# A change to a kernel

A Trainium2 kernel in raw Bass. Each change is traced through the code before it is run; then its result is given, and at the end why.

## The inputs

From the reference program:

~~~python
D_MODEL = 1024
BATCH = 1
SEQ = 512
DEPTH = 1
DEC_BATCH = 1
DEC_SEQ = 2048
PAST_LEN = 128
GRID_W = 64
GLA_HEADS = 4
GLA_DK = 64
GLA_DV = 128
GLA_LOWRANK = 16
GLA_TAU = 16.0
GLA_CHUNK = 64
NA_HEADS = 8
NA_DH = 64
NA_WIN_R = 8
NA_WIN_C = 16
NA_QBLOCK_C = 16
NA_BAND_C = 32
MIX_W = GLA_HEADS * GLA_DV + NA_HEADS * NA_DH
D_FF = 2816
CONV_W = 3
LN_EPS = 1e-5
RMS_EPS = 1e-6
DEEPNORM_ALPHA = (2.0 * DEPTH) ** 0.25
DEEPNORM_BETA = (8.0 * DEPTH) ** -0.25
IN_SIZES = (GLA_HEADS * GLA_DK, GLA_HEADS * GLA_DK, GLA_HEADS * GLA_DV, GLA_HEADS * GLA_DV,
            2 * GLA_LOWRANK, NA_HEADS * NA_DH, NA_HEADS * NA_DH, NA_HEADS * NA_DH)
IN_W = sum(IN_SIZES)
kernel_name = 'hymba_gla_natten_deepnorm_encoder'
_drawn_inputs = setup_inputs
def setup_inputs(seed: int = 0) -> dict:
    key = jax.random.key(seed)
    ks = jax.random.split(key, 24)
    nrm = lambda k, shape, scale: jax.random.normal(k, shape, jnp.float32) * scale
    gain = lambda k, shape: 1.0 + 0.02 * jax.random.normal(k, shape, jnp.float32)
    return {
        'x_prompt': nrm(ks[0], (BATCH, SEQ, D_MODEL), 1.0),
        'x_sample': nrm(ks[1], (DEC_BATCH, DEC_SEQ, D_MODEL), 1.0),
        'ln_in_g': gain(ks[2], (D_MODEL,)),
        'ln_in_b': nrm(ks[3], (D_MODEL,), 0.02),
        'w_in': nrm(ks[4], (DEPTH, D_MODEL, IN_W), D_MODEL ** -0.5),
        'gla_gate_w_fwd': nrm(ks[5], (DEPTH, GLA_LOWRANK, GLA_HEADS * GLA_DK), GLA_LOWRANK ** -0.5),
        'gla_gate_b_fwd': nrm(ks[6], (DEPTH, GLA_HEADS * GLA_DK), 0.1),
        'gla_gate_w_bwd': nrm(ks[7], (DEPTH, GLA_LOWRANK, GLA_HEADS * GLA_DK), GLA_LOWRANK ** -0.5),
        'gla_gate_b_bwd': nrm(ks[8], (DEPTH, GLA_HEADS * GLA_DK), 0.1),
        'gla_norm_g': gain(ks[9], (DEPTH, GLA_DV)),
        'na_rpb': nrm(ks[10], (DEPTH, NA_HEADS, 2 * NA_WIN_R - 1, 2 * NA_WIN_C - 1), 0.1),
        'w_out': nrm(ks[11], (DEPTH, MIX_W, D_MODEL), DEEPNORM_BETA * MIX_W ** -0.5),
        'ln1_g': gain(ks[12], (DEPTH, D_MODEL)),
        'ln1_b': nrm(ks[13], (DEPTH, D_MODEL), 0.02),
        'w_up': nrm(ks[14], (DEPTH, D_MODEL, 2 * D_FF), D_MODEL ** -0.5),
        'conv_w': nrm(ks[15], (DEPTH, CONV_W, 2 * D_FF), CONV_W ** -0.5),
        'conv_b': nrm(ks[16], (DEPTH, 2 * D_FF), 0.02),
        'w_down': nrm(ks[17], (DEPTH, D_FF, D_MODEL), DEEPNORM_BETA * D_FF ** -0.5),
        'ln2_g': gain(ks[18], (DEPTH, D_MODEL)),
        'ln2_b': nrm(ks[19], (DEPTH, D_MODEL), 0.02),
    }
def setup_inputs(seed=0):
    import zlib
    import numpy as np
    out = dict(_drawn_inputs(seed))
    spreads = {}
    factors = {'gla_gate_w_fwd': 3.559,
     'gla_gate_b_fwd': 8.0,
     'gla_gate_w_bwd': 3.74,
     'gla_gate_b_bwd': 8.0,
     'gla_norm_g': 8.0,
     'na_rpb': 8.0,
     'ln1_g': 2.77,
     'conv_b': 6.759,
     'ln2_g': 8.43,
     'ln2_b': 8.253,
     'ln1_b': 6.307}
    for name, (base, spread) in spreads.items():
        noise = np.random.default_rng([zlib.crc32(name.encode()), seed]).standard_normal(out[name].shape)
        drawn = base * np.exp(spread * noise) if base else spread * noise
        out[name] = __import__('jax').numpy.asarray(drawn.astype(out[name].dtype))
    for name, factor in factors.items():
        out[name] = (out[name] * factor).astype(out[name].dtype)
    return out
~~~

## The kernel

This version passes the check below. Parts that the changes do not touch are left out, as marked.

~~~python
from contextlib import ExitStack
import concourse.bass as bass
from concourse import mybir
import numpy as np
ALU = mybir.AluOpType
ACT = mybir.ActivationFunctionType
F32 = mybir.dt.float32
F32R = mybir.dt.float32r
I32 = mybir.dt.int32
AX_X = mybir.AxisListType.X
P = 128
D = 1024
KC = D // P
T_PROMPT, T_SAMPLE = 512, 2048
TOK = T_PROMPT + T_SAMPLE
BLK = 512
NBLK = TOK // BLK
TPB = BLK // P
NT = TOK // P
GLA_H, DK, DV, LOWRANK, TAU, CHUNK = 4, 64, 128, 16, 16.0, 64
# ... lines 21 to 29 left out
UNITS = 4
def by_blocks(eng, n, body):
    with eng.Fori(0, n - 1) as b:
# ... lines 33 to 36 left out
def hold(eng, sem, value):
    eng.wait_ge(sem, value)
    eng.nop(nofuse=True)
# ... lines 40 to 44 left out
class Store:
# ... lines 46 to 48 left out
    def sb(self, name, shape, dt=F32):
        return self.ctx.enter_context(self.nc.sbuf_tensor(f"{self.stage}_{name}", shape, dt))
    def ps(self, name, shape, dt=F32):
        return self.ctx.enter_context(self.nc.psum_tensor(f"{self.stage}_{name}", shape, dt))
    def sem(self, name):
        if self.cleared:
            return self.nc.alloc_semaphore(name=f"{self.stage}_{name}")
        self.sems.append(self.ctx.enter_context(self.nc.semaphore(f"{self.stage}_{name}")))
        return self.sems[-1]
    def pool_dma_sem(self, name):
        return self.ctx.enter_context(self.nc.semaphore(f"{self.stage}_{name}"))
    def start(self):
        with self.nc.Block() as block:
            @block.sync
            def _(sp):
                for sem in self.sems:
                    sp.sem_inc(sem, START)
NPASS = 4
PER_PASS = NBLK * KC
NSTEP = NPASS * PER_PASS
QK, VG01, VG23, NV = range(NPASS)
VG_BLOCKS = range(VG01 * NBLK, NV * NBLK)
VG_W = 2 * P
XRING, WRING, RAWS, TILES = 6, 10, 3, 8
TURN_AHEAD, LOAD_AHEAD = 3, 5
# ... lines 74 to 90 stand in the diff
        return [s + by for s in steps]
    def before(steps, n):
        return sum(s < n for s in steps)
    def upto(steps, n):
        return sum(s <= n for s in steps)
# ... lines 96 to 117 stand in the diff
        st = Store(nc, ctx, "front", cleared=True)
        ident = st.sb("ident", [P, P])
        xr = st.sb("xr", [P, XRING, 2, BLK], F32R)
        w = st.sb("w", [P, WRING, 2, BLK], F32R)
        raw = st.sb("raw", [P, RAWS, BLK])
        region = st.sb("region", [P, TILES, D])
        flat = region[:].rearrange("p t d -> p (t d)")
        gains = st.sb("gains", [P, 2, D])
        lr_raw, lrw = st.sb("lr_raw", [P, KC, 2 * LOWRANK]), st.sb("lrw", [P, KC, 4 * LOWRANK], F32R)
        out_lr = st.sb("out_lr", [4 * LOWRANK, BLK])
        out = st.sb("out", [P, UNITS, BLK])
        reset = st.sb("reset", [P, BLK])
        stats, agg = st.sb("stats", [P, TILES, 2, 6]), st.sb("agg", [P, TILES, 2])
        std, rstd = (st.sb(n, [P, TILES]) for n in ("std", "rstd"))
        eps, rms_eps = st.sb("eps", [P, 1]), st.sb("rms_eps", [P, 1])
        wg, bg = st.sb("wg", [4 * LOWRANK, GLA_H, P]), st.sb("bg", [P, GLA_H])
# ... lines 134 to 163 left out
        turned, x_hi, x_lo = st.sem("turned"), st.sem("x_hi"), st.sem("x_lo")
        xt_stored = [st.sem(f"xt_stored_{i}") for i in range(XRING)]
        xt_in = [st.sem(f"xt_in_{i}") for i in range(XRING)]
        w_in = [st.sem(f"w_in_{i}") for i in range(RAWS)]
        w_hi, w_lo = st.sem("w_hi"), st.sem("w_lo")
        lrw_hi, lrw_lo = st.sem("lrw_hi"), st.sem("lrw_lo")
        stepped, acc_done = st.sem("stepped"), st.sem("acc_done")
        copied = [st.sem(f"copied_{u}") for u in range(UNITS)]
        gated, gate_gained = st.sem("gated"), st.sem("gate_gained")
        out_stored = [st.sem(f"out_stored_{u}") for u in range(UNITS)]
        lr_done, lr_copied, lr_stored = st.sem("lr_done"), st.sem("lr_copied"), st.sem("lr_stored")
        lr_in, qk_in, v_in = ([st.sem(f"{n}_{i}") for i in range(2)] for n in ("lr_in", "qk_in", "v_in"))
        z_done, z_copied, soft_step = st.sem("z_done"), st.sem("z_copied"), st.sem("soft_step")
        la_done, cum_done, rest_done = st.sem("la_done"), st.sem("cum_done"), st.sem("rest_done")
        exp_done = st.sem("exp_done")
        k_end_done, k_in_done, q_in_done = st.sem("k_end_done"), st.sem("k_in_done"), st.sem("q_in_done")
        k_turned, k_tok_done, u_done = st.sem("k_turned"), st.sem("k_tok_done"), st.sem("u_done")
        u_fwd, u_bwd = st.sem("u_fwd"), st.sem("u_bwd")
        fwd_step, bwd_step = ([st.sem(f"{n}_{i}") for i in range(2)] for n in ("fwd_step", "bwd_step"))
        rep_done = st.sem("rep_done")
        kq_stored = [st.sem(f"kq_stored_{i}") for i in range(2)]
        okq_in, ov_in, og_in = ([st.sem(f"{n}_{i}") for i in range(2)] for n in ("okq_in", "ov_in", "og_in"))
        a_done, a_masked, o_done = st.sem("a_done"), st.sem("a_masked"), st.sem("o_done")
        squared, o_rooted, o_inverted, normed = (st.sem(n) for n in ("squared", "o_rooted", "o_inverted", "normed"))
        o_turned, o_hi, o_lo = st.sem("o_turned"), st.sem("o_hi"), st.sem("o_lo")
        mix_stored = [st.sem(f"mix_stored_{i}") for i in range(2)]
        block = ctx.enter_context(nc.Block())
        NIN, NOUT = len(ins), len(outs)
        LAST_OUT = max(out_step) + 10
        STEPS = max(NSTEP + TAIL, LAST_OUT + 1)
        def need(eng, sem, value):
            if value > 0:
                eng.wait_ge(sem, value)
        def stored_by(blk):
# ... lines 198 to 203 stand in the diff
        def w_place_free(eng, m):
            if m >= WRING:
                p, kc = divmod(m - WRING, KC)
                eng.wait_ge(stepped, p * PER_PASS + PER_PASS - KC + kc + 1)
        def splits_at(n):
            return [m for m in range(NPASS * KC) if max(split_step(m), -1) == n]
        def is_kc(n, kc):
            return 0 <= n < NSTEP and n % KC == kc
        def ready_tile(eng, T):
            eng.wait_ge(gained, 2 * (T + 1))
        def lanes(direction):
            return slice(0, DK) if direction == 0 else slice(DK, P)
        def tok_rows(b, t):
            return slice(b * BLK + t * P, b * BLK + (t + 1) * P)
        def cols(b):
            return slice(b * BLK, (b + 1) * BLK)
        @block.sync
        def _(sp):
# ... lines 222 to 225 left out
                sp.dma_start(region[:, T % TILES, :], x[T * P:(T + 1) * P, :]).then_inc(x_in[T % TILES], 16)
            def store_xln(T):
                ready_tile(sp, T)
                sp.dma_start(xln[T * P:(T + 1) * P, :], region[:, T % TILES, :]).then_inc(xln_stored[T % TILES], 16)
            def load_w(m):
                if m >= RAWS:
                    sp.wait_ge(w_lo, m - RAWS + 1)
                sp.dma_start(raw[:, m % RAWS, :], w_pass[m // KC, m % KC]).then_inc(w_in[m % RAWS], 16)
            def store_xt(m):
                sp.wait_ge(x_lo, m + 1)
                sp.dma_start(xt_s[m // KC, m % KC], xr[:, m % XRING].bitcast(F32)).then_inc(xt_stored[m % XRING], 16)
            def load_xt(n):
                m = n % PER_PASS
                if n - XRING < PER_PASS:
                    sp.wait_ge(xt_stored[(n - XRING) % XRING], 16 * ((n - XRING) // XRING + 1))
# ... lines 241 to 249 stand in the diff
                        sp.wait_ge(copied[u], blk + 1)
                        sp.dma_start(tok_v[tok_rows(b, u), pair], out[:, u, 0:VG_W]).then_inc(out_stored[u], 16)
                    for u in range(UNITS):
                        sp.wait_ge(gate_gained, VG_BLOCKS.index(blk) * UNITS + u + 1)
                        sp.dma_start(tok_g[tok_rows(b, u), pair], out[:, u, VG_W:]).then_inc(out_stored[u], 16)
                    return
                for u in range(UNITS):
                    sp.wait_ge(copied[u], blk + 1)
                    dst = qk_s[u, :, cols(b)] if p == QK else tok_nv[tok_rows(b, u), :]
                    sp.dma_start(dst, out[:, u, :]).then_inc(out_stored[u], 16)
            def copy_bias(a, side):
                src = rpb_pad[side::2, ROWS_U - 1 - a:ROWS_U - 1 - a + BIAS_ROWS, :].rearrange("h (o r) x -> h o (r x)", o=1)
# ... lines 262 to 269 stand in the diff
            def load_lr(i):
                b = ins[i][1]
                if i >= 2:
                    sp.wait_ge(z_done, i - 1)
                sp.wait_ge(lr_stored, 16 * (b + 1))
                sp.dma_start(lr[:, i % 2, :], lr_s[:, cols(b)]).then_inc(lr_in[i % 2], 16)
            def load_qk(i):
                h, b = ins[i]
                if i >= 2:
                    sp.wait_ge(k_end_done, i - 1)
                    sp.wait_ge(k_in_done, i - 1)
                    sp.wait_ge(q_in_done, i - 1)
                sp.wait_ge(out_stored[h], 16 * (QK * NBLK + b + 1))
                for d in range(2):
                    sp.dma_start(k[lanes(d), i % 2, :], qk_s[h, DK:P, cols(b)]).then_inc(qk_in[i % 2], 16)
                    sp.dma_start(q[lanes(d), i % 2, :], qk_s[h, 0:DK, cols(b)]).then_inc(qk_in[i % 2], 16)
            def token_major(src, h, b):
                return src[cols(b), h * DV:(h + 1) * DV].rearrange("(t p) d -> p t d", p=P)
            def load_v(i):
                h, b = ins[i]
# ... lines 290 to 293 left out
            def store_kq(i):
                h, b = ins[i]
# ... lines 296 to 298 left out
            def load_out(j):
                h, b = outs[j]
                i = in_no[h, b]
                if j >= 2:
                    sp.wait_ge(o_done, j - 1)
# ... lines 304 to 312 left out
            def store_mix(j):
                h, b = outs[j]
# ... lines 315 to 334 left out
            for n in range(STEPS):
# ... lines 336 to 348 left out
                    if b + 1 < NBLK and kc in (5, 6):
                        for t in (2 * (kc - 5), 2 * (kc - 5) + 1):
                            store_xln((b + 1) * TPB + t)
                    if b + 2 < NBLK and kc in (5, 6):
                        for t in (2 * (kc - 5), 2 * (kc - 5) + 1):
                            load_x((b + 2) * TPB + t)
                if n and n % KC == 0 and n <= NSTEP:
                    store_out(n // KC - 1)
                    if n <= PER_PASS:
                        store_lr(n // KC - 1)
                for i in at(shifted(in_step, -3), n):
                    load_lr(i)
                for i in at(in_step, n):
                    load_qk(i)
                for i in at(shifted(in_step, 4), n):
# ... lines 364 to 372 stand in the diff
            for u in range(UNITS):
                sp.wait_ge(out_stored[u], 16 * stored_by(NPASS * NBLK))
            sp.wait_ge(rep_done, 32 * ROWS_U)
            for i in range(TILES):
                sp.wait_ge(xln_stored[i], 16 * len(range(i, NT, TILES)))
            for i in range(2):
                sp.wait_ge(mix_stored[i], 32 * len(range(i, NOUT, 2)))
        @block.gpsimd
        def _(pool):
            def gain_gate(blk, u):
                tile = out[:, u, VG_W:].rearrange("p (h d) -> p h d", d=DV)
                wide = norm_gain[:].rearrange("p (h d) -> p h d", h=1).to_broadcast([P, 2, DV])
                pool.wait_ge(gated, VG_BLOCKS.index(blk) * UNITS + u + 1)
                pool.tensor_tensor(tile, tile, wide, ALU.mult).then_inc(gate_gained, 1)
            def scale_keys(i):
# ... lines 388 to 393 left out
            for n in range(STEPS):
                p, b, kc = n // PER_PASS, n % PER_PASS // KC, n % KC
                if p in (VG01, VG23) and kc == KC - 1:
# ... lines 397 to 401 left out
        def _(act):
# ... lines 403 to 413 left out
            def slice_hi(m):
                act.wait_ge(turned, m + 1)
                if m >= XRING:
                    act.wait_ge(stepped, m - XRING + 1)
                    act.wait_ge(xt_stored[m % XRING], 16 * (m // XRING))
                act.activation(xr[:, m % XRING, 0, :], bank[:, m % 2, :], ACT.Copy).then_inc(x_hi, 1)
            def evict(n, u):
                blk = n // KC
                if u < UNITS - 1:
                    act.wait_ge(acc_done, blk * (UNITS - 1) + u + 1)
                else:
                    act.wait_ge(stepped, n + 1)
                need(act, out_stored[u], 16 * stored_by(blk))
                if blk in VG_BLOCKS:
# ... lines 428 to 431 left out
                act.wait_ge(lr_done, b + 1)
                need(act, lr_stored, 16 * b)
                act.activation(out_lr[:], bank[0:4 * LOWRANK, 2, :], ACT.Copy).then_inc(lr_copied, 1)
            def softplus(i):
                h, s = ins[i][0], i % 2
                act.wait_ge(z_done, i + 1)
                need(act, k_turned, i - 1)
                act.activation(z[:, s, :], ps_z, ACT.Identity, bias=bg[:, h:h + 1]).then_inc(z_copied, 1)
                act.wait_ge(z_copied, i + 1)
                need(act, q_in_done, i - 1)
                act.activation(e[:, s, :], z[:, s, :], ACT.Abs).then_inc(soft_step, 1)
                act.wait_ge(soft_step, 3 * i + 1)
                act.activation(e[:, s, :], e[:, s, :], ACT.Exp, scale=-1.0).then_inc(soft_step, 1)
                act.wait_ge(soft_step, 3 * i + 2)
                act.activation(e[:, s, :], e[:, s, :], ACT.Ln, bias=1.0).then_inc(soft_step, 1)
# ... lines 447 to 455 stand in the diff
                               scale=1.0 / TAU).then_inc(exp_done, 1)
                act.activation(decay[DK:P, h % 2, chunks], e[DK:P, s, 0::CHUNK], ACT.Exp,
                               scale=1.0 / TAU).then_inc(exp_done, 1)
                need(act, kq_stored[s], 16 * (i // 2))
                act.activation(kq[:, s, 0, :], e[:, s, :], ACT.Exp, scale=-1.0 / TAU).then_inc(exp_done, 1)
                act.activation(kq[:, s, 1, :], e[:, s, :], ACT.Exp, scale=1.0 / TAU).then_inc(exp_done, 1)
            def copy_keys(i):
                act.wait_ge(k_turned, i + 1)
                if i >= 2:
                    act.wait_ge(u_done, 2 * (i - 1))
# ... lines 466 to 473 stand in the diff
                    act.wait_ge(u_done, 2 * i + half + 1)
                    first = b * CPB + half + 1
                    count = GT - 1 if half and first - 1 + CPB - 2 in [c1 - 1 for _, c1 in SEQS] else GT
                    act.activation(state[h % 2][0:DK, first:first + 2 * count - 1:2, :],
                                   ps_u[0:DK, half, 0:count * DV].rearrange("p (t d) -> p t d", d=DV),
                                   ACT.Copy).then_inc(u_fwd, 1)
            def squares(j):
                act.wait_ge(o_done, j + 1)
                need(act, o_inverted, j)
                for t in range(GT):
                    ins_ = act.activation(square[:, t, :], ps_o[:, t * DV:(t + 1) * DV], ACT.Square,
                                          accum_out=ss[:, t:t + 1])
                ins_.then_inc(squared, 1)
                act.wait_ge(squared, j + 1)
                need(act, normed, j)
# ... lines 489 to 497 left out
            for n in range(-1, STEPS):
# ... lines 499 to 520 left out
                for i in at(copy_at, n):
# ... lines 522 to 528 left out
                for j in at(hi_at, n):
                    out_hi(j)
                for j in at(root_at, n):
                    squares(j)
        @block.vector
        def _(dve):
# ... lines 535 to 560 left out
            def slice_lo(m):
                dve.wait_ge(x_hi, m + 1)
                dve.tensor_tensor(xr[:, m % XRING, 1, :], bank[:, m % 2, :], xr[:, m % XRING, 0, :].bitcast(F32),
                                  ALU.subtract).then_inc(x_lo, 1)
            def evict(n, u):
                blk = n // KC
                if blk in VG_BLOCKS:
                    dve.wait_ge(gated, VG_BLOCKS.index(blk) * UNITS + u + 1)
                else:
                    dve.wait_ge(acc_done, blk * (UNITS - 1) + u + 1)
                need(dve, out_stored[u], 16 * stored_by(blk))
                width = VG_W if blk in VG_BLOCKS else BLK
                dve.tensor_copy(out[:, u, 0:width], acc[:, u, 0:width]).then_inc(copied[u], 1)
            def cumulate(i):
# ... lines 575 to 580 left out
                dve.tensor_tensor_scan(e[DK:P, s, ::-1], reset[DK:P, :], z[DK:P, s, ::-1], 0.0,
                                       ALU.mult, ALU.add).then_inc(cum_done, 1)
                dve.wait_ge(cum_done, 2 * (i + 1))
                for d, end in ((0, CHUNK - 1), (1, 0)):
                    by_chunk = e[lanes(d), s, :].rearrange("p (c i) -> p c i", i=CHUNK)
                    whole = by_chunk[:, :, end:end + 1].to_broadcast([DK, CPB, CHUNK])
                    dve.tensor_tensor(z[lanes(d), s, :].rearrange("p (c i) -> p c i", i=CHUNK), whole, by_chunk,
                                      ALU.subtract).then_inc(rest_done, 1)
            def scale(i):
                s = i % 2
                dve.wait_ge(qk_in[s], 64 * (i // 2 + 1))
                dve.wait_ge(exp_done, 5 * i + 1)
                dve.tensor_tensor(z[:, s, :], k[:, s, :], z[:, s, :], ALU.mult).then_inc(k_end_done, 1)
                dve.wait_ge(exp_done, 5 * i + 5)
                dve.scalar_tensor_tensor(kq[:, s, 1, :], q[:, s, :], DK ** -0.5, kq[:, s, 1, :],
# ... lines 596 to 603 stand in the diff
                    dve.wait_ge(u_done, 2 * i + half + 1)
                    skip = int(half == 0 and b * CPB in [c0 for c0, _ in SEQS])
                    first = b * CPB + half - 1 + 2 * skip
                    count = GT - skip
                    dve.tensor_copy(state[h % 2][DK:P, first:first + 2 * count - 1:2, :],
                                    ps_u[DK:P, half, skip * DV:].rearrange("p (t d) -> p t d", d=DV)).then_inc(u_bwd, 1)
            def update(h, d, n):
# ... lines 611 to 619 stand in the diff
                                         ALU.mult, ALU.add).then_inc(done, 1)
            def mask(j):
                need(dve, o_done, j)
                dve.wait_ge(a_done, j + 1)
                for d, (ps, a) in enumerate(((ps_f, a_f), (ps_b, a_b))):
                    m = causal[:, d:d + 1, :].to_broadcast([P, GT, P])
                    ins_ = dve.copy_predicated(a[:], m, ps.rearrange("p (t i) -> p t i", i=P))
                ins_.then_inc(a_masked, 1)
            def normalise(j):
                dve.wait_ge(o_rooted, j + 1)
                dve.reciprocal(rinv[:], rinv[:]).then_inc(o_inverted, 1)
                dve.wait_ge(o_inverted, j + 1)
                dve.wait_ge(og_in[j % 2], 16 * (j // 2 + 1))
                need(dve, o_turned, j)
                for t in range(GT):
# ... lines 635 to 642 left out
            for c0, c1 in SEQS:
                dve.memset(state_a[0:DK, c0, :], 0.0).then_inc(consts_set, 1)
                dve.memset(state_a[DK:P, c1 - 1, :], 0.0).then_inc(consts_set, 1)
# ... lines 646 to 656 left out
            for n in range(-1, STEPS):
# ... lines 658 to 678 left out
                if n == PER_PASS:
# ... lines 680 to 682 left out
                    for c0, c1 in SEQS:
                        dve.memset(state[1][0:DK, c0, :], 0.0).then_inc(state_set, 1)
                        dve.memset(state[1][DK:P, c1 - 1, :], 0.0).then_inc(state_set, 1)
                for m in splits_at(n):
                    split(m)
                for i in at(copy_at, n):
# ... lines 689 to 691 left out
                for j in at(mask_at, n):
                    mask(j)
                for j in at(lo_at, n):
                    out_lo(j)
                for j in at(norm_at, n):
# ... lines 697 to 702 left out
        def _(pe):
            def turn(m):
                b, kc = divmod(m, KC)
# ... lines 706 to 714 left out
            def dense(n):
                p, b, kc = n // PER_PASS, n % PER_PASS // KC, n % KC
                blk, m = n // KC, p * KC + kc
                if p == 0:
                    pe.wait_ge(x_lo, n + 1)
                else:
                    uses = len(range(n % XRING, n + 1, XRING)) - len(range(n % XRING, PER_PASS, XRING))
                    pe.wait_ge(xt_in[n % XRING], 16 * uses)
                if b == 0:
                    pe.wait_ge(w_lo, m + 1)
                xh, xl = xr[:, n % XRING, 0, :], xr[:, n % XRING, 1, :]
# ... lines 726 to 736 left out
                for u in range(UNITS):
                    part = slice(u * P, (u + 1) * P)
                    if kc == 0:
                        need(pe, copied[u], blk)
# ... lines 741 to 748 left out
            def logits(i, n):
                h, s = ins[i][0], i % 2
# ... lines 751 to 764 left out
            def chunk_sums(i, n):
                pe.wait_ge(k_tok_done, i + 1)
                pe.wait_ge(v_in[i % 2], 16 * (i // 2 + 1))
                need(pe, u_fwd, 2 * i)
                need(pe, u_bwd, 2 * i)
# ... lines 770 to 774 left out
                        mm = pe.matmul(ps_u[:, c, t * DV:(t + 1) * DV], k_tok[rows, i % 2, t, :], v[rows, i % 2, t, :],
                                       start=True, stop=True)
                        if t == GT - 1:
                            mm.then_inc(u_done, 1)
            def scores(j, n):
                pe.wait_ge(okq_in[j % 2], 16 * (j // 2 + 1))
                need(pe, z_copied, upto(logit_at, n))
                need(pe, k_tok_done, upto(turn_at, n))
                need(pe, a_masked, j)
                for t in range(GT):
                    part = slice(t * P, (t + 1) * P)
                    for d, ps in enumerate((ps_f, ps_b)):
                        mm = pe.matmul(ps[:, part], okq[lanes(d), j % 2, 0, part], okq[lanes(d), j % 2, 1, part],
                                       start=True, stop=True)
                mm.then_inc(a_done, 1)
            def outputs(j, n):
# ... lines 791 to 798 stand in the diff
                for t in range(GT):
                    part = slice(t * P, (t + 1) * P)
                    pe.matmul(ps_o[:, part], a_f[:, t, :], ov[:, j % 2, t, :], start=True, stop=False)
                    pe.matmul(ps_o[:, part], a_b[:, t, :], ov[:, j % 2, t, :], start=False, stop=True)
                    for c in range(2):
                        rows = slice(c * CHUNK, (c + 1) * CHUNK)
                        col = t * P + c * CHUNK
                        mm = pe.matmul(ps_o[rows, part], okq[:, j % 2, 1, col:col + CHUNK],
                                       state[h % 2][:, b * CPB + 2 * t + c, :], start=False, stop=True,
                                       skip_group_check=True)
                mm.then_inc(o_done, 1)
            def turn_back(j, n):
                pe.wait_ge(normed, j + 1)
                need(pe, o_lo, j)
                need(pe, u_fwd, 2 * upto(sum_at, n))
                need(pe, u_bwd, 2 * upto(sum_at, n))
# ... lines 815 to 847 left out
UNITS_NA = ((0, 2, 4, 0), (2, 3, 4, 8), (3, 4, 0, 20), (5, 4, 0, 20), (7, 3, 0, 36))
# ... lines 849 to 852 left out
PARTS = ((8, 4, 12, 4), (20, 0, 16, 12), (36, 0, 12, 16), (0, 4, 8, 20))
# ... lines 854 to 857 left out
N_WRING, N_XRING, N_AHEAD, N_S = 12, 8, 6, 4
def natten_masks():
    a, c = np.divmod(np.arange(P), QB_C)
    col = np.full((P, 3, BAND), MASKED, np.float32)
    kc = np.arange(BAND)[None, :]
    for t, start in enumerate((np.maximum(c - 8, 0), c, np.minimum(c + 8, 16))):
        col[:, t][(kc >= start[:, None]) & (kc < start[:, None] + WIN_C)] = 0.0
    row = np.full((P, TABLE_ROWS), MASKED, np.float32)
    for at, e0, n, start in ((0, 4, 8, np.full(P, 4)), (8, 4, 12, np.maximum(a, 4)),
                             (20, 0, 16, a), (36, 0, 12, np.minimum(a, 4))):
# ... lines 868 to 870 left out
def natten(nc, xt_s, w_pair, tok_v, rpb_rep, col_mask, row_mask, ident_in, mix_hi, mix_lo):
# ... lines 872 to 876 left out
    def at(n, by):
        return [j for j, s in enumerate(start) if s + by == n]
    with nc.cleanup_on_exit(), ExitStack() as ctx:
        st = Store(nc, ctx, "near", cleared=True)
# ... lines 881 to 884 left out
        xr = st.sb("xr", [P, N_XRING, 2, BLK], F32R)
# ... lines 886 to 900 left out
        xt_in = [st.sem(f"xt_in_{i}") for i in range(N_XRING)]
# ... lines 902 to 913 left out
        def need(eng, sem, value):
            if value > 0:
                eng.wait_ge(sem, value)
        def half_of(side):
            return slice(side * DH, (side + 1) * DH)
        def split_step(m):
            p, kc = divmod(m, KC)
# ... lines 921 to 923 left out
        def w_place_free(eng, m):
            if m >= N_WRING:
                p, kc = divmod(m - N_WRING, KC)
                eng.wait_ge(stepped, p * PER_PASS + PER_PASS - KC + kc + 1)
# ... lines 928 to 934 left out
        def _(sp):
            def load_xt(n):
                _, b, kc = where(n)
                need(sp, stepped, n - N_XRING + 1)
                sp.dma_start(xr[:, n % N_XRING].bitcast(F32), xt_s[b, kc]).then_inc(xt_in[n % N_XRING], 16)
# ... lines 940 to 959 left out
            def store(j):
                p, u, _ = jobs[j]
# ... lines 962 to 964 left out
                for hl, dst in enumerate((mix_hi, mix_lo)):
# ... lines 966 to 977 left out
            for n in range(STEPS):
# ... lines 979 to 985 left out
                for i, (_, _, after) in enumerate(GROUPS_AFTER):
# ... lines 987 to 998 left out
        def _(pool):
            pool.wait_ge(consts_in, 48)
            for p in range(PAIRS):
                pool.wait_ge(bias_in, (p + 1) * 16 * ROWS_U)
                for i, (row, e0, n, after) in enumerate(PARTS):
                    if p:
                        pool.wait_ge(biased, 2 * ((p - 1) * JOBS + after))
                    done = (p * len(PARTS) + i) * 6
                    for side in range(2):
                        for t, x in enumerate(COL_AT):
                            pool.tensor_tensor(table[:, side, t, row:row + n, :], bias[:, side, e0:e0 + n, x:x + BAND],
                                               cmask[:, t:t + 1, :].to_broadcast([P, n, BAND]), ALU.add).then_inc(col_added, 1)
                    for side in range(2):
                        for t in range(3):
                            part = table[:, side, t, row:row + n, :]
                            pool.wait_ge(col_added, done + side * 3 + t + 1)
# ... lines 1015 to 1017 left out
        def _(act):
# ... lines 1019 to 1060 left out
        def _(dve):
# ... lines 1062 to 1077 left out
            def add_bias(j):
                p, u, cb = jobs[j]
                _, groups, _, row = UNITS_NA[u]
# ... lines 1081 to 1125 left out
        def _(pe):
            def dense(n):
                p, b, kc = where(n)
                B, m = n // KC, p * KC + kc
                pe.wait_ge(xt_in[n % N_XRING], 16 * (n // N_XRING + 1))
                if n % PER_PASS < KC:
                    pe.wait_ge(w_lo, m + 1)
                xs = xr[:, n % N_XRING, 0, :], xr[:, n % N_XRING, 1, :]
# ... lines 1134 to 1143 left out
            def scores(j):
                p, u, cb = jobs[j]
                first, groups, _, _ = UNITS_NA[u]
                pe.wait_ge(qk_lo, 2 * (p * NBLK + (4, 1, 2, 3, 3)[u] + 1))
                need(pe, biased, 2 * j)
                for i, (a, b) in enumerate(((0, 0), (0, 1), (1, 0))):
# ... lines 1150 to 1165 left out
            def weigh_values(j):
                p, u, cb = jobs[j]
                first, groups, _, _ = UNITS_NA[u]
                pe.wait_ge(pt_act, j + 1)
                pe.wait_ge(pt_dve, j + 1)
                if cb == 0:
                    need(pe, o_lo, unit_no(j))
                    for i, (g0, g1, _) in enumerate(GROUPS_AFTER):
# ... lines 1174 to 1191 left out
HALF = D // 2
EDGE = 2
# ... lines 1194 to 1211 left out
def trunk(nc, xln, mix_hi, mix_lo, w_out, w_up, w_down, wo_s, wu_s, wd_s, conv, ln1_g, ln1_b, ln2_g, ln2_b, ident_in,
          x1, y_all):
    table = slot_table()
    place = {key: n for n, key in enumerate(table)}
    fresh = [b == 0 for _, b, _ in table]
    fresh_no, load_no, store_no = [], [], []
    loads, stores = [0] * NW, [0] * NW
    for n in range(len(table)):
        fresh_no.append(sum(fresh[:n]))
        store_no.append(stores[n % NW])
# ... lines 1222 to 1225 left out
        load_no.append(loads[n % NW])
    n_fresh = sum(fresh)
    with ExitStack() as ctx:
        st = Store(nc, ctx, "trunk")
# ... lines 1230 to 1234 left out
        hb = st.sb("hb", [P, 2, 2, BLK + EDGE])
# ... lines 1236 to 1274 left out
        last_sum, last_in, last_out = st.sem("last_sum"), st.sem("last_in"), st.sem("last_out")
# ... lines 1276 to 1278 left out
        def need(eng, sem, value):
            if value > 0:
                eng.wait_ge(sem, value)
# ... lines 1282 to 1295 left out
        def ring_free(eng, n):
            if n >= NW:
                eng.wait_ge(w_used, n - NW + 1)
                if fresh[n - NW]:
                    eng.wait_ge(w_stored[n % NW], 16 * (store_no[n - NW] + 1))
        def load_split(eng, n):
            stage, b, j = table[n]
            ring_free(eng, n)
            if b == LAST and stage == DOWN and j >= NW:
                eng.wait_ge(acc_step, 4 * (j - NW + 1))
            if b == 1:
                first = place[stage, 0, j]
                eng.wait_ge(w_stored[first % NW], 16 * (store_no[first] + 1))
            src = (wo_s, wu_s, wd_s)[stage][j]
            eng.dma_start(w[:, n % NW].bitcast(F32), src).then_inc(w_in[n % NW], 16)
        def gk_free(eng, b, r):
            if r >= NGK:
                old = r - NGK
                if old % 2:
                    eng.wait_ge(w_used, place[DOWN, b, old // 2] + 1)
                else:
                    eng.wait_ge(gk_used, b * FC + old // 2 + 1)
            elif b < LAST:
                eng.wait_ge(w_used, place[MIX, b + 1, SLOTS_MIX // 2 + r // 2] + 1)
# ... lines 1320 to 1330 left out
        def _(sp):
            def scratch_of(key):
                stage, _, j = key
# ... lines 1334 to 1337 left out
            def load_m(b, kc):
# ... lines 1339 to 1341 left out
                for hl, src in enumerate((mix_hi, mix_lo)):
                    sp.dma_start(m[:, hl, kc].bitcast(F32), src[kc * P:(kc + 1) * P, cols]).then_inc(m_in[kc], 16)
            unstored = []
            for n, (stage, b, j) in enumerate(table):
                if fresh[n]:
# ... lines 1347 to 1351 left out
                    unstored.append(n)
# ... lines 1353 to 1370 left out
        def _(pool):
# ... lines 1372 to 1420 left out
            pool.dma_start(y_last, x1[TOK - 1:TOK, :]).then_inc(last_in, 16)
            finish(LAST, 0)
            for i, t in enumerate(range(1, TPB)):
# ... lines 1424 to 1432 left out
        def _(act):
# ... lines 1434 to 1450 left out
            def up(b, u):
                c, s = divmod(u, 2)
# ... lines 1453 to 1457 left out
                act.activation(hb[:, i, s, at:at + BLK], ps_h[:, u % NBANK, :], ACT.Copy)
# ... lines 1459 to 1472 left out
            for n, (stage, b, j) in enumerate(table):
# ... lines 1474 to 1509 left out
        def _(dve):
# ... lines 1511 to 1534 left out
            def statistics(b, stage):
                k = norms(b, stage)
                for t in range(TPB):
                    ins = measure(b, stage, 1, t)
                ins.then_inc(stats_done, 1)
                dve.wait_ge(stats_done, k + 1)
                for t in range(TPB):
                    ins = dve.bn_aggr(agg[:, t, :], stats[:, t].rearrange("p h s -> p (h s)"))
                ins.then_inc(var_done, 1)
# ... lines 1544 to 1572 left out
            def edge_in(b, c, s):
                if b:
# ... lines 1575 to 1577 left out
                    dve.tensor_copy(hb[:, c % 2, s, 0:EDGE], carry[:, c, s, :]).then_inc(edge_set, 1)
# ... lines 1579 to 1585 left out
            def up(b, u):
                c, s = divmod(u, 2)
# ... lines 1588 to 1594 left out
                dve.scalar_tensor_tensor(out, hb[:, i, s, a_j:a_j + BLK], tap[:, a_j:a_j + 1], out,
                                         ALU.mult, ALU.add).then_inc(conv_step, 1)
                if b:
                    need(dve, edge_set, ((b - 1) * FC + c) * 2 + s + 1)
                    dve.tensor_copy(carry[:, c, s, :], hb[:, i, s, BLK:BLK + EDGE]).then_inc(edge_saved, 1)
# ... lines 1600 to 1604 left out
                dve.scalar_tensor_tensor(out, hb[:, i, s, b_j:b_j + BLK], tap[:, b_j:b_j + 1], out,
# ... lines 1606 to 1610 left out
            def last_token():
                dve.wait_ge(edge_saved, (NBLK - 1) * 2 * FC)
                for j in range(2):
                    for s in range(2):
                        ins = dve.tensor_tensor(last_t[:, j, s, :], carry[:, :, s, j], cw[:, :, 1 - s, j], ALU.mult)
                    ins.then_inc(last_step, 1)
# ... lines 1617 to 1619 left out
                for s in range(2):
                    ins = dve.tensor_tensor(last_t[:, 0, s, :], last_t[:, 0, s, :], cw[:, :, 1 - s, 3], ALU.add)
                ins.then_inc(last_step, 1)
# ... lines 1623 to 1627 left out
            def last_rows(j):
                n = place[DOWN, LAST, j]
                half, pair = divmod(j, SLOTS_DOWN // 2)
# ... lines 1631 to 1642 left out
            dve.memset(hb[:, :, :, 0:1], 0.0).then_inc(consts_set, 1)
            dve.memset(hb[:, :, :, BLK + 1:BLK + 2], 0.0).then_inc(consts_set, 1)
# ... lines 1645 to 1647 left out
            for n, (stage, b, j) in enumerate(table):
# ... lines 1649 to 1696 left out
            end = 2 * NBLK - 1
            def end_norm(i, agg_of, std_of, rstd_of, offset_of, stats_of):
                dve.wait_ge(stats_done, end + i + 1)
                dve.bn_aggr(agg_of, stats_of).then_inc(var_done, 1)
                dve.wait_ge(std_done, end + i + 1)
                dve.reciprocal(rstd_of, std_of).then_inc(rstd_done, 1)
                dve.wait_ge(rstd_done, end + i + 1)
# ... lines 1704 to 1709 left out
            dve.wait_ge(last_in, 16)
# ... lines 1711 to 1715 left out
            for half in range(2):
                ins = dve.bn_stats(stats_last[:, half, :], y_last[:, half * HALF:(half + 1) * HALF])
            ins.then_inc(stats_done, 1)
# ... lines 1719 to 1725 left out
            for i, t in enumerate(range(1, TPB)):
# ... lines 1727 to 1729 left out
        def _(pe):
            def ready(n):
# ... lines 1732 to 1763 left out
            def mix(n, b, j):
                half, pair = divmod(j, SLOTS_MIX // 2)
# ... lines 1766 to 1778 left out
            def down(n, b, j):
                half, pair = divmod(j, SLOTS_DOWN // 2)
# ... lines 1781 to 1795 left out
            for n, (stage, b, j) in enumerate(table):
                ready(n)
# ... lines 1798 to 1815 left out
def encoder(nc, a, y_all):
# ... lines 1817 to 1819 left out
    xt_s, qk_s = scratch("xt_s", NBLK, KC, P, 2, BLK), scratch("qk_s", GLA_H, P, TOK)
    lr_s, kq_s = scratch("lr_s", 4 * LOWRANK, TOK), scratch("kq_s", GLA_H, NBLK, P, 2, BLK)
# ... lines 1822 to 1825 left out
    project_gla(nc, a["x"], a["ln_in_g"], a["ln_in_b"], a["w_pass"], a["w_lr"], a["w_gate"], a["b_gate"],
                a["gla_norm_g"], a["ident"], a["causal"], a["rpb_pad"], xln, xt_s, qk_s, lr_s, kq_s,
                tok_v, tok_g, tok_nv, rpb_rep, mix_hi, mix_lo)
    natten(nc, xt_s, a["w_pair"], tok_nv, rpb_rep, a["col_mask"], a["row_mask"], a["ident"], mix_hi, mix_lo)
    trunk(nc, xln, mix_hi, mix_lo, a["w_out"], a["w_up"], a["w_down"], wo_s, wu_s, wd_s, a["conv"],
          a["ln1_g"], a["ln1_b"], a["ln2_g"], a["ln2_b"], a["ident"], x1, y_all)
def layouts(x_prompt, x_sample, ln_in_g, ln_in_b, w_in, gla_gate_w_fwd, gla_gate_b_fwd, gla_gate_w_bwd,
# ... lines 1833 to 1836 left out
    cut = np.cumsum([GLA_H * DK, GLA_H * DK, GLA_H * DV, GLA_H * DV, 2 * LOWRANK, NA_H * DH, NA_H * DH])
    gq, gk, gv, gg, glr, nq, nk, nv = np.split(w, cut, axis=1)
    by_head = np.stack([gq.reshape(D, GLA_H, DK), gk.reshape(D, GLA_H, DK)], axis=2).reshape(D, UNITS * P)
    half = GLA_H * DV // 2
    passes = np.stack([by_head] + [np.concatenate([gv[:, i:i + half], gg[:, i:i + half]], axis=1) for i in (0, half)] + [nv])
    pairs = np.stack([nq.reshape(D, PAIRS, P), nk.reshape(D, PAIRS, P)], axis=2).transpose(1, 0, 2, 3)
    w_gate = np.zeros((GLA_H, 2 * LOWRANK, P), np.float32)
    w_gate[:, :LOWRANK, :DK] = np.asarray(gla_gate_w_fwd)[0].reshape(LOWRANK, GLA_H, DK).transpose(1, 0, 2)
    w_gate[:, LOWRANK:, DK:] = np.asarray(gla_gate_w_bwd)[0].reshape(LOWRANK, GLA_H, DK).transpose(1, 0, 2)
    w_gate = np.concatenate([w_gate, w_gate], axis=1).transpose(1, 0, 2)
    b_gate = np.concatenate([np.asarray(v)[0].reshape(GLA_H, DK) for v in (gla_gate_b_fwd, gla_gate_b_bwd)], axis=1)
# ... lines 1848 to 1882 left out
~~~

## The check

Each version is built for the chip and then run in the instruction-level simulator with its race detector on. The run must end, and the outputs must be finite and agree with the reference within bounds. A version can fail by a data race, a semaphore race, a deadlock, NaN or inf, wrong values, a read of memory that it has not written, or a refusal by the build. The simulator fills memory that was never written with NaN and refuses most reads of bytes that still belong to an earlier tile. The race detector takes semaphore waits and drains, with what follows from them, as order. Queue order serves between TensorE's matmuls and transposes, except in the row-tile case below; on another engine it does not order a compute instruction's write after an earlier compute instruction's read, whatever the distance. It also counts as data races, when nothing orders them, two engines on one PSUM bank and 32-partition quadrant, reads included; two matmuls from different row tiles of one tiling mode into one bank and quadrant; and two Pool instructions in which different Q7 cores both read or both write the same 16 partitions, the cores being counted from each operand's start partition. A wait on an engine's compute instruction covers its earlier compute instructions. Most reads of SBUF or PSUM bytes last written under another tensor's name are refused, padding included.

## Change 1, to the kernel above

~~~diff
--- before.py
+++ after.py
@@ -74,17 +74,24 @@
 GT = TPB
 SEQS = ((0, T_PROMPT // CHUNK), (T_PROMPT // CHUNK, NCHUNK))
 CPB = BLK // CHUNK
-IN_AT = {0: [45, 53, 61, 69, 77], 1: [49, 57, 65, 73, 81], 2: [109, 113, 117, 121, 125], 3: [129, 133, 137, 141, 145]}
-OUT_AT = {0: [96, 99, 102, 105, 108], 1: [112, 116, 120, 124, 128], 2: [144, 148, 152, 155, 158],
-          3: [160, 163, 166, 169, 172]}
+UP_BLOCKS, DOWN_BLOCKS = tuple(range(NBLK)), tuple(range(NBLK - 1, -1, -1))
+IN_BLOCKS = (UP_BLOCKS, UP_BLOCKS, DOWN_BLOCKS, DOWN_BLOCKS)
+OUT_BLOCKS = (DOWN_BLOCKS, DOWN_BLOCKS, UP_BLOCKS, UP_BLOCKS)
+PASS_BLOCKS = (UP_BLOCKS, UP_BLOCKS, DOWN_BLOCKS, UP_BLOCKS)
+IN_AT = {0: [46, 61, 65, 69, 77], 1: [53, 57, 73, 81, 85], 2: [91, 96, 112, 115, 118], 3: [109, 125, 128, 131, 134]}
+OUT_AT = {0: [88, 92, 95, 99, 104], 1: [107, 110, 113, 119, 122], 2: [129, 132, 135, 138, 142],
+          3: [145, 148, 151, 154, 157]}
 TAIL = 4
 def project_gla(nc, x, ln_g, ln_b, w_pass, w_lr, w_gate, b_gate, norm_g, ident_in, causal_in,
                 rpb_pad, xln, xt_s, qk_s, lr_s, kq_s, tok_v, tok_g, tok_nv, rpb_rep, mix_hi, mix_lo):
-    ins = sorted(((h, b) for h in range(GLA_H) for b in range(NBLK)), key=lambda hb: IN_AT[hb[0]][hb[1]])
-    outs = [(h, b) for h in range(GLA_H) for b in range(NBLK)]
+    ins = sorted(((h, b) for h in range(GLA_H) for b in range(NBLK)),
+                 key=lambda hb: IN_AT[hb[0]][IN_BLOCKS[hb[0]].index(hb[1])])
+    outs = [(h, b) for h in range(GLA_H) for b in OUT_BLOCKS[h]]
     in_no = {hb: i for i, hb in enumerate(ins)}
-    in_step = [IN_AT[h][b] for h, b in ins]
-    out_step = [OUT_AT[h][b] for h, b in outs]
+    out_no = {hb: j for j, hb in enumerate(outs)}
+    in_step = [IN_AT[h][IN_BLOCKS[h].index(b)] for h, b in ins]
+    out_step = [OUT_AT[h][OUT_BLOCKS[h].index(b)] for h, b in outs]
+    out_load = [max(s - 4, out_step[j - 2] + 5) if j >= 2 else s - 4 for j, s in enumerate(out_step)]
     def at(steps, n):
         return [i for i, s in enumerate(steps) if s == n]
     def shifted(steps, by):
@@ -96,22 +103,29 @@
     logit_at, turn_at, sum_at = in_step, shifted(in_step, 6), shifted(in_step, 8)
     soft_at, cum_at, exp_at, scale_at, ktok_at, copy_at = (shifted(in_step, k) for k in (1, 2, 3, 4, 7, 9))
     score_at, o_at, back_at = out_step, shifted(out_step, 2), shifted(out_step, 6)
-    mask_at, root_at, norm_at, hi_at, lo_at = (shifted(out_step, k) for k in (1, 3, 4, 7, 8))
+    mask_at, root_at, norm_at, hi_at, lo_at = (shifted(out_step, k) for k in (1, 3, 4, 6, 7))
     fwd = [(c, c + 1) for c0, c1 in SEQS for c in range(c0, c1 - 1)]
-    bwd = [(c, c - 1) for c0, c1 in SEQS for c in range(c1 - 1, c0, -1)]
+    bwd = [(c, c - 1) for c0, c1 in reversed(SEQS) for c in range(c1 - 1, c0, -1)]
     CHAIN = len(fwd)
+    def early(h):
+        return int(IN_BLOCKS[h] == DOWN_BLOCKS)
     def chain_steps():
         todo = {}
         for h in range(GLA_H):
-            n = 0
-            for b in range(NBLK):
+            d, n = early(h), 0
+            for b in IN_BLOCKS[h]:
                 ready = copy_at[in_no[h, b]] + 1
-                for i in range(sum(CPB * b <= c < CPB * (b + 1) for c, _ in fwd)):
-                    todo.setdefault(ready + i // 2, []).append((h, 0, n))
+                for i in range(sum(CPB * b <= c < CPB * (b + 1) for c, _ in (fwd, bwd)[d])):
+                    todo.setdefault(ready + i // 2, []).append((h, d, n))
                     n += 1
-            start, end = copy_at[in_no[h, NBLK - 1]] + 1, OUT_AT[h][0]
-            for i in range(CHAIN):
-                todo.setdefault(start + i * (end - start) // CHAIN, []).append((h, 1, i))
+            d, n, begin = 1 - d, 0, copy_at[in_no[h, IN_BLOCKS[h][-1]]] + 1
+            for b in OUT_BLOCKS[h]:
+                count = sum(CPB * b <= to < CPB * (b + 1) for _, to in (fwd, bwd)[d])
+                end = out_step[out_no[h, b]] + 1
+                for i in range(count):
+                    todo.setdefault(begin + i * (end - begin) // count, []).append((h, d, n))
+                    n += 1
+                begin = end
         return todo
     updates = chain_steps()
     with nc.cleanup_on_exit(), ExitStack() as ctx:
@@ -198,6 +212,16 @@
             return blk + sum(i < blk for i in VG_BLOCKS)
         def chains(h):
             return (h // 2 + 1) * CHAIN
+        def made(h, d, b):
+            return chains(h) - CHAIN + 1 + max(n for n, (_, to) in enumerate((fwd, bwd)[d]) if to // CPB == b)
+        def used(h, d, b):
+            return chains(h) - CHAIN + 1 + max(n for n, (c, _) in enumerate((fwd, bwd)[d]) if c // CPB == b)
+        def outputs_past(eng, h, b):
+            if h >= 2:
+                eng.wait_ge(o_done, out_no[h - 2, max(b - 1, 0)] + 1)
+        def block_of(n):
+            p, k = divmod(n // KC, NBLK)
+            return PASS_BLOCKS[p][k]
         def split_step(m):
             p, kc = divmod(m, KC)
             return (p - 1) * PER_PASS + PER_PASS - KC - 1 + kc if p else kc - TURN_AHEAD
@@ -241,9 +265,9 @@
                 if n < 2 * PER_PASS:
                     sp.wait_ge(xt_stored[m % XRING], 16 * (m // XRING + 1))
                 sp.wait_ge(stepped, n - XRING + 1)
-                sp.dma_start(xr[:, n % XRING].bitcast(F32), xt_s[m // KC, m % KC]).then_inc(xt_in[n % XRING], 16)
+                sp.dma_start(xr[:, n % XRING].bitcast(F32), xt_s[block_of(n), n % KC]).then_inc(xt_in[n % XRING], 16)
             def store_out(blk):
-                p, b = divmod(blk, NBLK)
+                p, b = blk // NBLK, block_of(blk * KC)
                 if blk in VG_BLOCKS:
                     pair = slice((p - VG01) * VG_W, (p - VG01 + 1) * VG_W)
                     for u in range(UNITS):
@@ -262,8 +286,9 @@
                 dst = rpb_rep[:, a, :, side * BIAS_ROWS * RPB_C:(side + 1) * BIAS_ROWS * RPB_C]
                 sp.dma_start(dst, src.to_broadcast([PAIRS, QB_C, BIAS_ROWS * RPB_C])).then_inc(rep_done, 16)
             def vg_stored(h, b):
+                p = VG01 + h // 2
                 for u in range(UNITS):
-                    sp.wait_ge(out_stored[u], 16 * stored_by((VG01 + h // 2) * NBLK + b + 1))
+                    sp.wait_ge(out_stored[u], 16 * stored_by(p * NBLK + PASS_BLOCKS[p].index(b) + 1))
             def store_lr(b):
                 sp.wait_ge(lr_copied, b + 1)
                 sp.dma_start(lr_s[:, cols(b)], out_lr[:]).then_inc(lr_stored, 16)
@@ -364,9 +389,9 @@
                     load_v(i)
                 for i in at(shifted(in_step, 6), n):
                     store_kq(i)
-                for j in at(shifted(out_step, -4), n):
+                for j in at(out_load, n):
                     load_out(j)
-                for j in at(shifted(out_step, 9), n):
+                for j in at(shifted(out_step, 8), n):
                     store_mix(j)
                 if NV * PER_PASS <= n < NSTEP and n % 2 == 0 and n % PER_PASS < 4 * ROWS_U:
                     copy_bias(*divmod(n % PER_PASS // 2, 2))
@@ -447,9 +472,9 @@
             def decays(i):
                 (h, b), s = ins[i], i % 2
                 act.wait_ge(rest_done, 2 * (i + 1))
-                if b == 0 and h >= 2:
-                    act.wait_ge(bwd_step[h % 2], chains(h - 2))
-                    act.wait_ge(fwd_step[h % 2], chains(h - 2))
+                if h >= 2:
+                    act.wait_ge(bwd_step[h % 2], used(h - 2, 1, b))
+                    act.wait_ge(fwd_step[h % 2], used(h - 2, 0, b))
                 chunks = slice(b * CPB, (b + 1) * CPB)
                 act.activation(z[:, s, :], z[:, s, :], ACT.Exp, scale=1.0 / TAU).then_inc(exp_done, 1)
                 act.activation(decay[0:DK, h % 2, chunks], e[0:DK, s, CHUNK - 1::CHUNK], ACT.Exp,
@@ -466,8 +491,7 @@
                 act.activation(k_tok[:, i % 2], ps_k.rearrange("p (t d) -> p t d", d=P), ACT.Copy).then_inc(k_tok_done, 1)
             def copy_sums(i):
                 h, b = ins[i]
-                if b == 0 and h >= 2:
-                    act.wait_ge(o_done, (h - 1) * NBLK)
+                outputs_past(act, h, b)
                 if (h, b) == (1, 0):
                     act.wait_ge(state_set, 2 * len(SEQS))
                 for half in range(2):
@@ -596,8 +620,7 @@
                                          ALU.mult, ALU.mult).then_inc(q_in_done, 1)
             def copy_sums(i):
                 h, b = ins[i]
-                if b == 0 and h >= 2:
-                    dve.wait_ge(o_done, (h - 1) * NBLK)
+                outputs_past(dve, h, b)
                 if (h, b) == (1, 0):
                     dve.wait_ge(state_set, 2 * len(SEQS))
                 for half in range(2):
@@ -611,9 +634,9 @@
                 c, to = (fwd, bwd)[d][n]
                 done, sums = ((fwd_step[h % 2], u_fwd), (bwd_step[h % 2], u_bwd))[d]
                 need(dve, done, chains(h) - CHAIN + n)
-                last_in = in_no[h, c // CPB if d == 0 else NBLK - 1]
+                last_in = in_no[h, c // CPB if d == early(h) else IN_BLOCKS[h][-1]]
                 dve.wait_ge(sums, 2 * (last_in + 1))
-                if d == 0:
+                if d == early(h):
                     dve.wait_ge(exp_done, 5 * last_in + 3)
                 s = state[h % 2][lanes(d)]
                 dve.scalar_tensor_tensor(s[:, to, :], s[:, c, :], decay[lanes(d), h % 2, c:c + 1], s[:, to, :],
@@ -791,8 +814,8 @@
                 h, b = outs[j]
                 pe.wait_ge(a_masked, j + 1)
                 pe.wait_ge(ov_in[j % 2], 16 * (j // 2 + 1))
-                pe.wait_ge(fwd_step[h % 2], chains(h))
-                pe.wait_ge(bwd_step[h % 2], chains(h))
+                pe.wait_ge(fwd_step[h % 2], made(h, 0, b))
+                pe.wait_ge(bwd_step[h % 2], made(h, 1, b))
                 need(pe, u_fwd, 2 * upto(sum_at, n))
                 need(pe, u_bwd, 2 * upto(sum_at, n))
                 need(pe, normed, j)
~~~

### Trace

1. The diff, hunk by hunk.
 - Tables: new `IN_AT`, `OUT_AT`, and block orders `IN_BLOCKS`, `OUT_BLOCKS`, `PASS_BLOCKS`; `ins`, `outs`, `out_no`, `in_step`, `out_step`, `out_load`.
 - Schedule: `hi_at`/`lo_at` move one step earlier; `bwd` walks the sequences in reverse; `early(h)` is added; `chain_steps` is rewritten.
 - Helpers: `made`, `used`, `outputs_past`, `block_of`.
 - SP: `load_xt` and `store_out` use `block_of`; `vg_stored` uses the pass order; `load_out` and `store_mix` move.
 - ACT: `decays` waits on `used`; `copy_sums` waits on `outputs_past`.
 - DVE: `copy_sums` gets the same wait; `update` uses `early(h)`.
 - PE: `outputs` waits on `made`.

2. Tables. NBLK = 5, KC = 8, PER_PASS = 40, CPB = 8, SEQS = (0,8),(8,40). Sorted, `ins` is h0b0@46, h1b0@53, h1b1@57, h0b1@61, h0b2@65, h0b3@69, h1b2@73, h0b4@77, h1b3@81, h1b4@85, h2b4@91 (i=10), h2b3@96, h3b4@109, h2b2@112, h2b1@115, h2b0@118, h3b3@125, then 128, 131, 134. `outs` has h0 blocks 4..0 at 88, 92, 95, 99, 104 and h1 blocks 4..0 at 107, 110, 113, 119, 122. Inputs are now as close as 3 steps.

3. Does 3-step spacing break the parity buffers? Input i+2 arrives 6 steps after i. `load_qk(i+2)` waits on `k_end_done`, `k_in_done` and `q_in_done` of i, all issued at s+4. `softplus(i+2)` at s+7 needs `k_turned` of i, turned at s+6. `chunk_sums` of i+1 at s+11 needs the copies of i at s+9. Each producer is issued earlier.

4. Are V loads after their stores? VG23 now runs blocks 4..0, so `store_out` falls at steps 88, 96, 104, 112, 120. `load_v` is at in_step+4, so h2 asks for b4 at 95, b3 at 100, b2 at 116, b1 at 119, b0 at 122. `vg_stored` counts `PASS_BLOCKS[p].index(b) + 1`, the position in the pass, which matches. Its call in `load_v` is among the left-out lines.

5. PE sharing of PSUM: does a score step meet a logit or turn step, so that `upto(logit_at, n)` counts an eviction still to come? Logits from 85 on are at 85, 91, 96, 109, 112, 115, 118, 125, 128, 131, 134, and turns are 6 later. Scores are at 88, 92, 95, 99, 104, 107, 110, 113, 119, 122, 129, 132, 135, 138, 142 and later. None is equal. Output steps (out+2) and back steps (out+6) likewise miss the sum steps 89, 93, 99, 104, 117, 120, 123, 126, 133, 136, 139, 142. A back step at 98 precedes a sum at 99, and `lo_at` now puts its low half at 99. The wait inside `chunk_sums` is left out.

6. Are state rows overwritten too early? `copy_sums` of h2b4 at step 100 writes backward rows 31..38 and forward rows 33..39. `outputs_past` waits for `o_done` of `out_no[0, 3] + 1` = 2, the outputs of h0b4 and h0b3. The latter waits for `made(0, 1, 3)`, whose last update is 25 -> 24. Rows from 25 up are then spent, so the write is covered. The wait is satisfiable, since h0b3 outputs are issued at 94.

7. `decays` for h2b4 runs at step 94. `used(0, 1, 4)` = 38-38+1+7 = 8 (c = 32 is n = 7). Those updates are scheduled by step 89. `used(0, 0, 4)` = 38: h0's last forward updates start at 87 (copy at 86, plus 1) and 7 of them at i//2 end at 90. Both are met.

8. `chain_steps`, late direction of h0. Here d = 1 and `begin` = 86+1 = 87. Targets in block 4 number 7 (38..32), steps 87 to 88. Block 3 has 8, from 89 up to 93. Block 2 has 8, from 93 up to 96. Block 1 has 8, from 96 up to 100. Block 0 has 7 with begin 100 and end 105: `100 + i*5 // 7` gives 100, 100, 101, 102, 102, 103, 104. These are n = 31..37, so the last backward update of h0, n = 37, is issued at DVE step 104.

9. `chain_steps`, early direction of h2. `early(2)` is 1, since `IN_BLOCKS[2]` is down, so d = 1. The first block is b4 with `copy_at` = 91+9 = 100 and `ready` = 101. Sources 32..39 give 8 updates at 101, 101, 102, 102, 103, 103, 104, 104. So h2's backward chain begins at step 101, before h0's backward chain ends at 104. Question: does the semaphore they share allow that overlap?

10. In `update`: `done, sums = ((fwd_step[h % 2], u_fwd), (bwd_step[h % 2], u_bwd))[d]`. Heads 0 and 2 share `bwd_step[0]`. Then `need(dve, done, chains(h) - CHAIN + n)`. For h = 2, n = 0, `chains(2)` = (2//2+1)*38 = 76, so the value is 76-38+0 = 38. Only `update` is shown incrementing `bwd_step[0]`, once per update.
 At step 101 the issued updates of h0's backward chain are n = 0..32 through step 100 and n = 33 at 101 (h0 is placed first in the list). That makes 34 increments. The missing four, n = 34..37, come later on the same queue, at 102, 102, 103, 104.
 The Trainium skill states that the VectorE queue is strict FIFO, so no later Vector instruction can pass the blocked wait. The wait for 38 therefore blocks the only source of its own increments.

11. Could something lift it? The DVE line that iterates `updates` is left out. The lists keyed by step are built here, and later steps are executed later in `for n in range(-1, STEPS)`. Even within a step, no order brings n = 37 from step 104 before step 101. The stale-data guard (`outputs_past`) does not help, as it concerns `o_done`, met at 94.

12. Consequence. DVE stops at step 101. PE `outputs` of h0b0 at 106 needs `made(0, 1, 0)` = 38 and never gets it; earlier, other engines stop on DVE's evictions and splits.
 The pattern repeats at h1/h3: h3b4 copies at 118, so its chain begins at 119, while h1's b0 targets run from 120 to 122 before reaching 38. Before the change, h2's chains started after h0's had ended (copy at 118 against a chain end at 96), so this wait was always met.

13. `update`'s remaining changes: `last_in` for the early direction uses c//CPB, which holds both the source decay and the target copy. The late direction drops the exp wait, but DVE has already waited `5 * i + 5` in `scale` of that last input. That closes.

14. Weighing: the self-wait on `bwd_step[0]` follows from printed numbers on every schedule. No earlier step found an unordered access or a wrong value, and the semaphore count depends on no timing. The forecast is a hang at step 101 on the Vector queue.

Verdict before the run: it deadlocks (chance of passing: 4 in 100).

### Result

The version deadlocked.

~~~text
DeadlockException: Deadlock detected!
simulate(): machine quiescent with 35 timeline(s) still parked — deadlock:
  core 0 I-1628: parked on SemWait { wait: SyncWait { sync_type: semaphore, id: 153, ant_name: Some("front_gated"), wait_mode: sem_ge_imm, wait_value: Some(33), wait_reg: None }, receive_overhead_ns: 35 }
  core 0 I-2413: parked on SemWait { wait: SyncWait { sync_type: semaphore, id: 180, ant_name: Some("front_u_done"), wait_mode: sem_ge_imm, wait_value: Some(23), wait_reg: None }, receive_overhead_ns: 8 }
  core 0 I-4049: parked on SemWait { wait: SyncWait { sync_type: semaphore, id: 185, ant_name: Some("front_bwd_step_0"), wait_mode: sem_ge_imm, wait_value: Some(38), wait_reg: None }, receive_overhead_ns: 11 }
  core 0 I-7316: parked on SemWait { wait: SyncWait { sync_type: semaphore, id: 149, ant_name: Some("front_copied_0"), wait_mode: sem_ge_imm, wait_value: Some(13), wait_reg: None }, receive_overhead_ns: 29 }
[cut]
~~~

## Trying a fix

Steps 9 and 10 found this: I-4049 is `update` for h2, n = 0, awaiting 38 on `front_bwd_step_0`. Its companions wait behind DVE; the message is cut. Per-head counters repair it, and also mend h1/h3 and the counts in `made` and `used`.

~~~diff
--- before.py
+++ after.py
@@ -194,5 +194,5 @@
         k_turned, k_tok_done, u_done = st.sem("k_turned"), st.sem("k_tok_done"), st.sem("u_done")
         u_fwd, u_bwd = st.sem("u_fwd"), st.sem("u_bwd")
-        fwd_step, bwd_step = ([st.sem(f"{n}_{i}") for i in range(2)] for n in ("fwd_step", "bwd_step"))
+        fwd_step, bwd_step = ([st.sem(f"{n}_{i}") for i in range(GLA_H)] for n in ("fwd_step", "bwd_step"))
         rep_done = st.sem("rep_done")
         kq_stored = [st.sem(f"kq_stored_{i}") for i in range(2)]
@@ -212,5 +212,5 @@
             return blk + sum(i < blk for i in VG_BLOCKS)
         def chains(h):
-            return (h // 2 + 1) * CHAIN
+            return CHAIN
         def made(h, d, b):
             return chains(h) - CHAIN + 1 + max(n for n, (_, to) in enumerate((fwd, bwd)[d]) if to // CPB == b)
@@ -474,6 +474,6 @@
                 act.wait_ge(rest_done, 2 * (i + 1))
                 if h >= 2:
-                    act.wait_ge(bwd_step[h % 2], used(h - 2, 1, b))
-                    act.wait_ge(fwd_step[h % 2], used(h - 2, 0, b))
+                    act.wait_ge(bwd_step[h - 2], used(h - 2, 1, b))
+                    act.wait_ge(fwd_step[h - 2], used(h - 2, 0, b))
                 chunks = slice(b * CPB, (b + 1) * CPB)
                 act.activation(z[:, s, :], z[:, s, :], ACT.Exp, scale=1.0 / TAU).then_inc(exp_done, 1)
@@ -633,5 +633,5 @@
             def update(h, d, n):
                 c, to = (fwd, bwd)[d][n]
-                done, sums = ((fwd_step[h % 2], u_fwd), (bwd_step[h % 2], u_bwd))[d]
+                done, sums = ((fwd_step[h], u_fwd), (bwd_step[h], u_bwd))[d]
                 need(dve, done, chains(h) - CHAIN + n)
                 last_in = in_no[h, c // CPB if d == early(h) else IN_BLOCKS[h][-1]]
@@ -815,6 +815,6 @@
                 pe.wait_ge(a_masked, j + 1)
                 pe.wait_ge(ov_in[j % 2], 16 * (j // 2 + 1))
-                pe.wait_ge(fwd_step[h % 2], made(h, 0, b))
-                pe.wait_ge(bwd_step[h % 2], made(h, 1, b))
+                pe.wait_ge(fwd_step[h], made(h, 0, b))
+                pe.wait_ge(bwd_step[h], made(h, 1, b))
                 need(pe, u_fwd, 2 * upto(sum_at, n))
                 need(pe, u_bwd, 2 * upto(sum_at, n))
~~~

Each chain now waits only for its own earlier updates, so h2 can start while h0 finishes. `outputs_past` still guards reused state rows, and `used` guards decay columns. Four more semaphores are needed; the printed identifiers suggest likely room below 256. A left-out use of the shared counters, or an ordering fault in the new schedule after step 101, could still surface. A pass is more likely than not. Chance of passing: 77 in 100.

The patched version passed the check.

The run confirms the prediction. The check is clean with four more semaphores, so no left-out line depended on the shared counters in a way that the check shows, which the forecast had left open; the patched version was not run on a chip. The counts in `made` and `used` were not themselves at fault: under the shared counter `update` held h2 until h0's 38, and the patch only restates them per head. The patch cures the fault: h2's backward chain still starts at step 101, and nothing of the change is given up beyond those semaphores. No run tested the `fwd_step` half alone, and its printed schedules did not overlap within a pair of heads.

## Why change 1 failed

A wait must not stand, on one in-order queue, ahead of increments that it needs. That is the arithmetic of the code plus the Trainium skill's page on PSUM, by which VectorE's queue is strict FIFO; a chip would hang too.

The trace in hindsight. The forecast was right. Steps 8 to 10 decided it, and their counts hold. Step 11 rested on the left-out line that iterates `updates`; the parked wait settles that doubt. Step 3 took `k_in_done` as issued at s+4, though its producer lies in left-out lines. Step 12 named the same fault on `bwd_step[1]`, for h3 against h1; no run reached it, and the patched version lacks it because each head has its own semaphore. The parked wait for 13 on `front_copied_0` fits step 12's remark that other engines stop before step 106: that wait stands at step 104, in PE's `dense` and in SP's `store_out`, and needs a DVE eviction. Step 12 was wrong to name splits there too: `split_step` places no weight split between steps 78 and 111, so no engine stops on one before step 106.

To carry over. When a new schedule interleaves two chains that share one cumulative semaphore on one in-order engine, count the increments already issued ahead of each wait: a wait for the older chain's total must not stand in front of that chain's last links.
